# A change to a kernel

A Trainium2 kernel in raw Bass. Each change is traced through the code before it is run; then its result is given, and at the end why.

## The inputs

From the reference program:

~~~python
D_MODEL = 1024
BATCH = 1
SEQ = 512
DEPTH = 2
GRID_W = 64
CTX_LEN = 256
EPS = 1e-6
ROPE_THETA = 10000.0
Q_BLOCK = 128
A_HEADS = 8
A_NOPE = 64
A_ROPE = 32
A_V = 64
A_QK = A_NOPE + A_ROPE
KV_LORA = 256
Q_LORA = 768
A_WIDTH = A_HEADS * A_V
B_HEADS = 4
B_DK = 64
B_DV = 128
B_KW = B_HEADS * B_DK
B_WIDTH = B_HEADS * B_DV
GATE_RANK = 16
GATE_TAU = 16.0
CHUNK = 64
C_HEADS = 16
C_HD = 64
C_WIDTH = C_HEADS * C_HD
WIN_ROWS = 8
WIN_COLS = 16
EVEN_SPLITS = (Q_LORA, KV_LORA, A_ROPE, A_WIDTH, B_KW, B_KW, B_WIDTH, 2 * GATE_RANK, B_WIDTH)
EVEN_IN = sum(EVEN_SPLITS)
ODD_IN = 4 * C_WIDTH
N_EVEN = (DEPTH + 1) // 2
N_ODD = DEPTH // 2
HEAD_DIM = 64
N_HEADS_MOBA = 8
N_HEADS_DIL = 8
N_HEADS_EVEN = N_HEADS_MOBA + N_HEADS_DIL
EVEN_WIDTH = N_HEADS_EVEN * HEAD_DIM
MOBA_BLOCK = 256
MOBA_TOPK = 3
MOBA_Q_CHUNK = 32
DIL_PAIRS = ((128, 1), (512, 4), (2048, 16))
N_HEADS_DIFF = 8
DIFF_HEAD_DIM = 64
DIFF_WIDTH = N_HEADS_DIFF * 2 * DIFF_HEAD_DIM
DIFF_Q_BLOCK = 128
def setup_inputs(seed=0):
    out = dict(first_inputs(seed))
    for name, value in second_inputs(seed + 1).items():
        if name != "x":
            out[name + "_2"] = value
    return out
def setup_inputs(seed=0):
    import zlib
    import numpy as np
    out = dict(_drawn_inputs(seed))
    spreads = {}
    factors = {'norm_g': 2.777,
     'ev_q_norm': 8.0,
     'ev_w_uq': 3.455,
     'ev_kv_norm': 8.0,
     'ev_q_gain': 8.0,
     'ev_k_gain': 8.0,
     'ev_gate_b': 6.049,
     'ev_gla_norm': 5.365,
     'od_q_gain': 8.0,
     'od_k_gain': 8.0,
     'od_rpb': 8.0,
     'even_norm_2': 7.739,
     'odd_lambda_q1_2': 7.984,
     'odd_lambda_k1_2': 5.828,
     'odd_lambda_k2_2': 5.196,
     'odd_subln_2': 3.956,
     'ffn_conv_b_2': 8.0,
     'ffn_norm_2': 3.674}
    for name, (base, spread) in spreads.items():
        noise = np.random.default_rng([zlib.crc32(name.encode()), seed]).standard_normal(out[name].shape)
        drawn = base * np.exp(spread * noise) if base else spread * noise
        out[name] = jnp.asarray(drawn.astype(out[name].dtype))
    for name, factor in factors.items():
        out[name] = (out[name] * factor).astype(out[name].dtype)
    return out
~~~

## The kernel

This version passes the check below. Parts that the changes do not touch are left out, as marked.

~~~python
import math
from contextlib import ExitStack
import numpy as np
import concourse.bass as bass
from concourse import mybir
F32 = mybir.dt.float32
F32R = mybir.dt.float32r
ACT = mybir.ActivationFunctionType
ALU = mybir.AluOpType
AX = mybir.AxisListType
D, L, C = 1024, 512, 256
N = L + C
KC = D // 128
SLOTS, TILE = 8, 1024
D_FF = 2816
FC = D_FF // 128
EPS, DIFF_EPS = 1e-6, 1e-5
LAMBDA_INIT = 0.8 - 0.6 * math.exp(-0.3)
NEG = -3e38
UNIT_KV, UNIT_Q, UNIT_K = 8.0, 2.0 ** 19, 45.0
# ... lines 21 to 38 stand in the diff
                  ("gla_norm", 4), ("od_q_gain", 1), ("od_k_gain", 1), ("even_norm", 8), ("odd_norm", 8),
                  ("ffn_norm", 16), ("final_norm", 8), ("subln", 1), ("sel", 2), ("conv_w", 2 * 3 * 44), ("conv_b", 2 * 44)]:
    VEC[_name] = _at
    _at += _n
NVEC = _at
CON = {}
_at = 0
for _name, _n in [("ident", 128), ("pair_ones", 128), ("tri", 256), ("strict", 256), ("keep", 256),
                  ("rot_mla", 128), ("rot", 128), ("rope_mla", 1024), ("window", 64)]:
# ... lines 48 to 50 left out
def program(nc, tokens, cond, weights, vec, con, gate_w, rpb, late, lam_in, out):
    ctx = ExitStack()
    with ctx:
# ... lines 54 to 57 left out
        XT = sbuf("XT", KC * N)
        HT = sbuf("HT", KC * N)
        WT = sbuf("WT", SLOTS * TILE)
        SB = sbuf("SB", 53184 - 2 * KC * N - SLOTS * TILE)
        PS = ctx.enter_context(nc.psum_tensor("PS", [128, 8, 512], F32))
        sems = {}
        def sem(name):
            if name not in sems:
                sems[name] = ctx.enter_context(nc.semaphore(name))
            return sems[name]
# ... lines 68 to 73 left out
        def view(at, chunks, width, parts=128):
            return chunked(SB, at, chunks, width, parts)
        def hview(at, chunks, width, parts=128):
            return chunked(HT, at, chunks, width, parts)
        X = chunked(XT, 0, KC, N)
        H = hview(0, KC, N)
        H5 = hview(0, KC, L)
        W = chunked(WT, 0, SLOTS, TILE)
        con_at = area(NCON)
        vec_at = area(NVEC)
        MOD = SB[:, area(96):top[0]].rearrange("p (c s) -> p c s", s=2)
        MG = SB[:, area(32):top[0]].rearrange("p (c s) -> p c s", s=2)
        STAT = SB[:, area(64):top[0]]
        COND = SB[:, area(256):top[0]]
        ONES = SB[:, area(128):top[0]]
        EPSV = SB[:, area(16):top[0]]
        ATS = SB[:, area(64):top[0]]
        NIL = EPSV[:, 4:5]
        BIG = (top[0] + 7) // 8 * 8
        assert BIG + 28768 <= 53184 - 2 * KC * N - SLOTS * TILE, BIG
        def con_(name, n, off=0, parts=128):
            return SB[0:parts, con_at + CON[name] + off:con_at + CON[name] + off + n]
        def vec_(name, i=0, parts=128):
            if isinstance(i, int):
                return SB[0:parts, vec_at + VEC[name] + i:vec_at + VEC[name] + i + 1]
            return SB[0:parts, bass.ds(i + (vec_at + VEC[name]), 1)]
        IDENT = con_("ident", 128)
        def over(name, tensor, at, shape):
            return nc.alloc_sbuf_tensor_at(name, shape, F32R, offset=placed[tensor] + 4 * at)
        H_HI = over("H_HI", "SB", BIG + 15360, [128, KC, L])
        H_LO = over("H_LO", "HT", 0, [128, KC, L])
# ... lines 105 to 110 stand in the diff
        W_SPLIT = over("W_SPLIT", "SB", BIG + 19456, [128, 2, 2, TILE])
        PROJ = view(BIG, EV_CHUNKS, N)
        TMP = BIG + EV_CHUNKS * N
        QH = hview(0, 8, N, 96)
        KH = view(BIG + GQ * N, 8, N, 96)
        V1 = view(BIG, 6, 512)
        GLOG = hview(0, 6, 512)
        GVT = hview(3072, 6, 512)
        KTM = view(TMP, 6, 256)
        KDEC = view(TMP + 1536, 6, 256)
        QT = view(TMP + 3072, 2, N)
        KT = view(TMP + 4608, 2, N)
        ATT = view(TMP + 6144, 2, 512)
        ST = view(TMP + 7168, 6, 256)
        OT = view(BIG + GV * N, 4, N)
        def tiles(name, n, body):
            g0 = FIRST_TILE[name]
# ... lines 128 to 177 left out
        def project_pe(pe, name, n, src, k, ntok, m=128, ready=None):
# ... lines 179 to 184 left out
            def body(q, s, rnd, slot):
                pe.wait_ge(sem(f"w_ready{slot}"), (rnd + 1) * 16)
# ... lines 187 to 192 left out
                for c in range(k):
                    if ready and isinstance(q, int) and 8 * q + s == 0:
                        pe.wait_ge(sem(ready[0]), ready[1] + c + 1)
                    for b, lo, hi in halves(ntok):
                        bank = s if banks == 8 else 2 * (s % 4) + b
                        last = pe.matmul(PS[0:m, bank, 0:hi - lo], W[:, slot, c * 128:c * 128 + m],
                                         src[:, c, lo:hi], start=(c == 0), stop=(c == k - 1))
                last.then_inc(sem("tile_used"), 1)
            tiles(name, n, body)(pe)
        class Modulation:
            def __init__(self, k, bank, turned_bank, row):
                self.k, self.bank, self.turned_bank, self.row = k, bank, turned_bank, row
                self.t0 = ADA_TILE[k] if k < 4 else FIRST_TILE["ada1"] + 4 * (k - 4)
                self.chunk = 4 * ADA[k]
# ... lines 207 to 222 stand in the diff
                if self.k == 3:
                    pe.wait_ge(sem("mod_added"), 3)
                for b in range(4):
                    last = pe.matmul(PS[:, self.turned_bank, 2 * b:2 * b + 2], self.row[:, b * 128:b * 128 + 128],
                                     SB[:, vec_at + VEC["sel"]:vec_at + VEC["sel"] + 2], start=True, stop=True)
                last.then_inc(sem("ada_turned"), 1)
            def added(self, v):
                v.wait_ge(sem("ada_turned"), self.k + 1)
                at = vec_at + VEC["ada_b"] + self.chunk
                v.tensor_tensor(MOD[:, self.chunk:self.chunk + 4, :], PS[:, self.turned_bank, 0:8].rearrange("p (c s) -> p c s", s=2),
                                SB[:, at:at + 4].unsqueeze(2).broadcast_to([128, 4, 2]), ALU.add).then_inc(sem("mod_added"), 1)
# ... lines 234 to 253 left out
        def late_hi_act(act, name):
            h0 = split_at[name][0]
            prev = LATE_NORMS[name][1]
            for c in range(KC):
                act.wait_ge(sem("evac_dve"), evacuated(prev)[1] + c + 1)
                act.activation(H_HI[:, c, :], X[:, c, 0:L], ACT.Identity, bias=NIL, scale=gain_late(name, c)).then_inc(sem("h_hi"), 1)
        def late_squares_act(act, name):
            k = 8 * list(LATE_NORMS).index(name)
            for c in range(KC):
# ... lines 263 to 265 left out
                act.activation(XSQ[c % 2], pieces(X[:, c, 0:L]), ACT.Square).then_inc(sem("squared"), 1)
# ... lines 267 to 277 left out
            pe.matmul(PS[:, 7, :], ONES, XSUM, start=True, stop=True).then_inc(sem("summed"), 1)
        def late_rs_act(act, name):
            i = norm(LATE_NORMS[name][0], 0)[0]
            act.wait_ge(sem("summed"), i + 1)
            act.activation(XRS, pieces(PS[:, 7, :]), ACT.Ln, bias=EPSV[:, 0:1], scale=1.0 / D).then_inc(sem("rs_log"), 1)
            act.wait_ge(sem("rs_log"), i + 1)
            act.activation(XRS, XRS, ACT.Exp, scale=-0.5).then_inc(sem("rs_ready"), 1)
        def residual_split_dve(v, name, add):
            h0 = split_at[name][0]
            for c in range(KC + 1):
                if c < KC:
                    add(c)
                if c >= 1:
                    v.wait_ge(sem("h_hi"), h0 + c)
                    v.scalar_tensor_tensor(H_LO[:, c - 1, :], X[:, c - 1, 0:L], gain_late(name, c - 1), H_HI[:, c - 1, :].bitcast(F32),
                                           ALU.mult, ALU.subtract).then_inc(sem("h_lo"), 1)
# ... lines 294 to 297 left out
        def split_w_act(act, name, take, before=None):
            g0, (h0, w0, n) = FIRST_TILE[name], split_at[name]
            def body(q, s, rnd, slot):
# ... lines 301 to 306 left out
                act.wait_ge(sem(f"w_ready{slot}"), (rnd + 1) * 16)
                if t is None or t >= 2:
                    act.wait_ge(sem("tile_used"), q * 8 + (g0 + s - 1))
                elif t == 0:
                    before(act)
                act.activation(W_SPLIT[:, s % 2, 0, :], W[:, slot, :], ACT.Copy).then_inc(sem("w_hi"), 1)
# ... lines 313 to 321 left out
        def split_w_pool(g, name):
            h0, w0, n = split_at[name]
            def body(q, s, rnd, slot):
                g.wait_ge(sem("w_hi"), q * 8 + (w0 + s + 1))
                g.tensor_tensor(W_SPLIT[:, s % 2, 1, :], W[:, slot, :], W_SPLIT[:, s % 2, 0, :].bitcast(F32), ALU.subtract)\
                 .then_inc(sem("w_lo"), 1)
            tiles(name, n, body)(g)
        def low_w_dve(v, name, t, slot):
            w0 = split_at[name][1]
            v.wait_ge(sem("w_hi"), w0 + t + 1)
            v.tensor_tensor(W_SPLIT[:, t % 2, 1, :], W[:, slot, :], W_SPLIT[:, t % 2, 0, :].bitcast(F32), ALU.subtract)\
# ... lines 333 to 361 stand in the diff
                early = name == "ev_in" and isinstance(q, int)
                if early and 8 * q + s < 3:
                    return
                act.wait_ge(sem(f"w_ready{slot}"), (rnd + 1) * 16)
                for h in range(2):
                    if isinstance(q, int) and w0 + 8 * q + s == 0:
                        pass
                    elif h == 0:
                        act.wait_ge(sem("half_used"), q * 8 + (w0 + s))
                    else:
                        act.wait_ge(sem("tile_used"), q * 8 + (g0 + s))
                    act.activation(W_HALF[:, h, 0, :], W[:, slot, h * 512:h * 512 + 512], ACT.Copy)\
# ... lines 374 to 380 left out
        def split_halves_pool(g, name, n):
            w0 = half_at[name]
            def body(q, s, rnd, slot):
                for h in range(2):
# ... lines 385 to 388 left out
                    g.tensor_tensor(W_HALF[:, h, 1, :], W[:, slot, h * 512:h * 512 + 512],
                                    W_HALF[:, h, 0, :].bitcast(F32), ALU.subtract).then_inc(sem("half_lo"), 1)
            tiles(name, n, body)(g)
        def project_halves_pe(pe, name, n, ntok, first=None):
# ... lines 393 to 398 left out
            def body(q, s, rnd, slot):
# ... lines 400 to 405 left out
                for h in range(2):
                    pe.wait_ge(sem("half_lo"), q * 16 + (2 * (w0 + s) + h + 1))
# ... lines 408 to 416 left out
                    last.then_inc(sem("tile_used" if h else "half_used"), 1)
            tiles(name, n, body)(pe)
        def project_split_pe(pe, name):
# ... lines 420 to 423 left out
            def body(q, s, rnd, slot):
# ... lines 425 to 429 left out
                if t == 7:
                    pe.wait_ge(sem("rs_log"), i + 1)
# ... lines 432 to 438 left out
                last.then_inc(sem("tile_used"), 1)
            tiles(name, n, body)(pe)
        def result(s, ntok, m=128):
            if ntok == L:
                return PS[0:m, s, :]
            return PS[0:m, 2 * (s % 4):2 * (s % 4) + 2, :].rearrange("p b n -> p (b n)")[:, 0:N]
        def evac_act(act, name, n, dst, ntok, m=128):
            g0 = FIRST_TILE[name]
            def body(q, s, rnd, slot):
                if s % 2 == 0:
                    act.wait_ge(sem("tile_used"), q * 8 + (g0 + s + 1))
# ... lines 450 to 452 left out
        def evac_dve(v, name, n, dst, ntok, m=128):
            g0 = FIRST_TILE[name]
            def body(q, s, rnd, slot):
                if s % 2:
                    if name == "ev_in" and isinstance(q, int) and 8 * q + s < 3:
                        v.wait_ge(sem("ev_early"), s + 1)
                    else:
                        v.wait_ge(sem("tile_used"), q * 8 + (g0 + s + 1))
                    v.tensor_copy(dst[:, q * 8 + s, 0:ntok], result(s, ntok, m)).then_inc(sem("evac_dve"), 1)
            tiles(name, n, body)(v)
        def residual_one(v, name, ntok, gate):
            g0 = FIRST_TILE[name]
            def add(t):
                v.wait_ge(sem("tile_used"), g0 + t + 1)
# ... lines 467 to 489 left out
        def norm_act(act, name, src, sq, chunks, ntok, width, eps, rs, ready):
# ... lines 491 to 497 left out
            act.wait_ge(sem("summed"), i + 1)
            act.activation(rs, result(0, ntok), ACT.Ln, bias=EPSV[:, eps:eps + 1], scale=1.0 / width).then_inc(sem("rs_log"), 1)
            act.wait_ge(sem("rs_log"), i + 1)
            act.activation(rs, rs, ACT.Exp, scale=-0.5).then_inc(sem("rs_ready"), 1)
# ... lines 502 to 508 left out
                    last.then_inc(sem("summed"), 1)
        def norm_pe(pe, name, sq, chunks, ntok):
            norm_some_pe(pe, name, sq, range(chunks), chunks, ntok)
        def norm_dve(v, name, src, dst, chunks, ntok, rs, gain):
            i, c0 = norm(name, chunks)
            v.wait_ge(sem("rs_ready"), i + 1)
            for c in range(chunks):
# ... lines 516 to 518 left out
                last.then_inc(sem("normed"), 1)
# ... lines 520 to 523 left out
        def wait_normed(eng, name):
            eng.wait_ge(sem("normed"), normed_at(name) + norm_no[name][1])
        def shift_split_dve(v, name, layer):
            for c in range(KC):
                v.wait_ge(sem("normed"), normed_at(name) + c + 1)
# ... lines 529 to 535 left out
        def shift_split_act(act, layer, some=range(KC)):
            for c in some:
                act.wait_ge(sem("shifted"), layer * KC + c + 1)
                act.activation(HN_HI[:, c, :], H[:, c, :], ACT.Copy).then_inc(sem("h_hi"), 1)
        class Projected:
# ... lines 541 to 557 left out
            def pe(self, pe):
                pe.wait_ge(sem("evac_act"), after(self.prev)[0])
                for t in range(24):
# ... lines 561 to 571 left out
                    if t < 16:
# ... lines 573 to 584 left out
                        last.then_inc(sem("tile_used"), 1)
                    else:
# ... lines 587 to 604 left out
                        last.then_inc(sem("tile_used"), 1)
                    if 4 <= t < 20:
                        r = t - 4
                        pe.wait_ge(sem("qk_raw"), self.raw0 + r + 1)
                        if r < 2:
                            pe.wait_ge(sem("rs_log"), self.i + 1)
# ... lines 611 to 613 left out
            def act(self, act, before=None):
                for t in range(26):
# ... lines 616 to 619 left out
                    if t == 4:
                        late_rs_act(act, self.name)
                        act.wait_ge(sem("col_summed"), self.k + 1)
                        act.activation(self.RC, PS[:, 5, 0:4], ACT.Ln, bias=EPSV[:, 0:1], scale=1.0 / D).then_inc(sem("rc_log"), 1)
                        act.wait_ge(sem("rc_log"), self.k + 1)
                        act.activation(self.RC, self.RC, ACT.Exp, scale=-0.5).then_inc(sem("rc_ready"), 1)
                    if t < 24:
                        act.wait_ge(sem(f"w_ready{(self.g0 + t) % SLOTS}"), ((self.g0 + t) // SLOTS + 1) * 16)
                        if t >= 2 or self.early:
                            act.wait_ge(sem("tile_used"), self.g0 + t - 1)
                        elif t == 0:
                            before(act)
                        act.activation(W_SPLIT[:, t % 2, 0, :], W[:, (self.g0 + t) % SLOTS, :], ACT.Copy).then_inc(sem("w_hi"), 1)
                    k = t - 2
                    if 0 <= k < 16:
                        act.wait_ge(sem("tile_used"), self.g0 + k + 1)
                        act.activation(QKE[:, k, :], PS[:, k % 6, :], ACT.Copy).then_inc(sem("qk_raw"), 1)
                    if k in (19, 23):
                        half = (k - 16) // 4
                        act.wait_ge(sem("rc_ready"), self.k + 1)
                        for tb in range(4):
                            if tb < 3:
                                act.wait_ge(sem("v_ready"), 6 * self.k + 3 * half + tb + 1)
                            else:
                                act.wait_ge(sem("tile_used"), self.g0 + k + 1)
                            act.activation(VTE[:, tb, half * 512:half * 512 + 512], PS[:, self.value_bank(half, tb), :], ACT.Identity,
                                           bias=NIL, scale=self.RC[:, tb:tb + 1]).then_inc(sem("v_out"), 1)
# ... lines 647 to 650 left out
            def turned(self, v, r):
# ... lines 652 to 655 left out
                v.tensor_tensor(self.T1[:, r % 2, :], x, self.CS, ALU.mult).then_inc(sem("qk_cos"), 1)
                v.wait_ge(sem("qk_turned"), self.turn0 + r + 1)
                v.tensor_tensor(self.T2[:, r % 2, :], PS[:, 6 + r % 2, :], self.SN, ALU.mult).then_inc(sem("qk_sin"), 1)
# ... lines 659 to 661 left out
            def dve(self, v, add):
# ... lines 663 to 668 left out
                for t in range(2, 24):
                    self.low(v, t)
                    if t == 4:
                        v.wait_ge(sem("rs_ready"), self.i + 1)
                        v.wait_ge(sem("late_in"), 32)
                        v.tensor_tensor(pieces(self.CS), pieces(std[1]), XRS, ALU.mult).then_inc(sem("tables"), 1)
                        v.tensor_tensor(pieces(self.SN), pieces(std[2]), XRS, ALU.mult).then_inc(sem("tables"), 1)
# ... lines 676 to 684 left out
        class Latent:
# ... lines 686 to 706 left out
            def tile(self, pe, i):
                bank = 2 * (i % 2)
                if i < 8:
                    t = self.uq + i
                    pe.wait_ge(sem(f"w_ready{t % SLOTS}"), (t // SLOTS + 1) * 16)
# ... lines 712 to 720 left out
                    last.then_inc(sem("tile_used"), 1)
# ... lines 722 to 724 left out
                if u == 0:
                    pe.wait_ge(sem(f"w_ready{t % SLOTS}"), (t // SLOTS + 1) * 16)
# ... lines 727 to 736 left out
                last.then_inc(sem("tile_used" if u == 3 else "k_projected"), 1)
            def k_projected(self, eng, j):
                if j % 4 == 3:
                    eng.wait_ge(sem("tile_used"), self.ukv + j // 4 + 1)
# ... lines 741 to 763 left out
            def value(self, pe, b):
                t = self.ukv + 2
                if b == 0:
                    pe.wait_ge(sem(f"w_ready{t % SLOTS}"), (t // SLOTS + 1) * 16)
# ... lines 768 to 773 left out
                last.then_inc(sem("tile_used" if b == 5 else "v_projected"), 1)
# ... lines 775 to 812 left out
            def factor(self, act, n):
# ... lines 814 to 818 left out
                if n < 4:
                    eps, scale, unit = EPSV[:, 0:1], 1.0 / parts, NIL
                elif n < 12:
                    eps, scale, unit = NIL[0:parts], 1.0 / UNIT_Q, EPSV[0:parts, 9:10]
                else:
                    eps, scale, unit = EPSV[0:parts, 7:8], 1.0 / parts / UNIT_K, EPSV[0:parts, 10:11]
                act.activation(rs, self.wide(4, parts), ACT.Ln, bias=eps, scale=scale).then_inc(sem("hd_log"), 1)
                act.wait_ge(sem("hd_log"), n + 1)
                act.activation(rs, rs, ACT.Exp, bias=unit, scale=-0.5).then_inc(sem("hd_rs"), 1)
            def act(self, act):
# ... lines 829 to 837 left out
                for i in range(19):
                    if i < 8:
# ... lines 840 to 844 left out
                        act.wait_ge(sem("tile_used"), self.uq + i + 1)
                        act.activation(QH[:, i, :], self.wide(2 * (i % 2), 96), ACT.Copy).then_inc(sem("q_out"), 1)
                        if i == 1:
# ... lines 848 to 850 left out
                            for k in range(2):
                                act.activation(self.SQ[96:97, k, :], self.wide(6, 128)[96:97, :], ACT.Identity, bias=EPSV[96:97, 5:6],
                                               scale=96 * EPS / 768).then_inc(sem("lat_eps"), 1)
                    if i == 2:
                        act.wait_ge(sem("lat_summed"), 2)
                        act.activation(self.RKV, self.wide(6, 128), ACT.Ln, bias=EPSV[:, 6:7], scale=1.0 / 256 / UNIT_KV).then_inc(sem("kv_log"), 1)
                        act.activation(self.RC, PS[:, 7, 300:306], ACT.Ln, bias=EPSV[:, 6:7], scale=1.0 / 256 / UNIT_KV).then_inc(sem("kv_log"), 1)
                        act.wait_ge(sem("kv_log"), 2)
                        act.activation(self.RKV, self.RKV, ACT.Exp, bias=EPSV[:, 8:9], scale=-0.5).then_inc(sem("kv_rs"), 1)
                        act.activation(self.RC, self.RC, ACT.Exp, bias=EPSV[:, 8:9], scale=-0.5).then_inc(sem("kv_rs"), 1)
# ... lines 861 to 864 left out
                    if 4 <= i < 8:
                        act.wait_ge(sem("gla_gated"), 1)
                        for h in (2 * (i - 4), 2 * (i - 4) + 1):
                            act.activation(KH[64:96, h, :], PROJ[64:96, KROPE, :], ACT.Copy).then_inc(sem("krope_in"), 1)
# ... lines 869 to 871 left out
                                act.wait_ge(sem("tile_used"), self.ukv + 3)
# ... lines 873 to 884 left out
            def normed(self, v, n):
# ... lines 886 to 930 left out
        class Heads:
            made = []
            normed = rotated = 0
# ... lines 934 to 956 left out
            def pool(self, g):
                def body(i):
# ... lines 959 to 966 left out
                    for j in range(self.ring):
                        x = self.src[:, i * self.ring + j, 0:self.ntok]
                        if self.rope:
# ... lines 970 to 974 left out
                            g.tensor_tensor(self.T1[:, j, :], x[:, 0:L], self.rope[1], ALU.mult).then_inc(sem("h_cos"), 1)
# ... lines 976 to 997 left out
            def act(self, act):
                if self.ones is None:
                    return
                def body(i):
                    peeled = isinstance(i, int) and i == 0
                    for j in range(self.ring):
# ... lines 1004 to 1007 left out
                        act.activation(self.RS[:, j, :], ps, ACT.Ln, bias=EPSV[0:self.parts, self.ln[0]:self.ln[0] + 1],
                                       scale=self.ln[1]).then_inc(sem("h_log"), 1)
                    for j in range(self.ring):
                        act.wait_ge(sem("h_log"), i * self.ring + (self.n0 + j + 1))
                        act.activation(self.RS[:, j, :], self.RS[:, j, :], ACT.Exp, scale=-0.5).then_inc(sem("h_rs"), 1)
# ... lines 1013 to 1079 left out
        class Pairs:
# ... lines 1081 to 1224 left out
            def act(self, act):
                for s in range(self.S + self.lag + 2):
# ... lines 1227 to 1230 left out
                    if self.gate is None and s - self.lag - 1 in self.final:
# ... lines 1232 to 1236 left out
                        act.activation(self.RT[:, 0:hi - lo], PS[:, 7, 0:hi - lo], ACT.Copy).then_inc(sem("at_rows"), 1)
            def maxima(self, v, s):
                for a in range(2):
# ... lines 1240 to 1242 left out
                    v.tensor_reduce(self.least(s, a), self.score_ps(s, a), AX.X, ALU.max, negate=True).then_inc(sem("at_masked"), 1)
            def masked(self, v, s):
# ... lines 1245 to 1256 left out
                for a in range(2):
# ... lines 1258 to 1260 left out
                    v.tensor_tensor_reduce(out=self.SM[:, a, 0:w], in0=PS[:, self.bank(s, a), 0:w], in1=self.mask(u, a, t),
                                           scale=-self.scale, scalar=ATS[:, 8 + a:9 + a] if n > 512 else -NEG,
# ... lines 1263 to 1307 left out
        class Differences(Pairs):
# ... lines 1309 to 1362 left out
            def copies_act(self, act, s):
# ... lines 1364 to 1367 left out
                act.activation(self.PT[:, s % 2, 0:b1 * 128], PS[:, 4, 0:b1 * 128], ACT.Copy).then_inc(sem("at_by_act"), 1)
            def act(self, act):
                for s in range(self.S + self.lag + 4):
# ... lines 1371 to 1376 left out
                    if s - self.lag - 3 in self.final:
# ... lines 1378 to 1381 left out
                        act.activation(self.RT, PS[:, 5, :], ACT.Ln, scale=1.0 / (128 * (1 - LAMBDA_INIT) ** 2)).then_inc(sem("df_log"), 1)
                        act.wait_ge(sem("df_log"), u + 1)
                        act.activation(self.RT, self.RT, ACT.Exp, scale=-0.5).then_inc(sem("df_rs"), 1)
# ... lines 1385 to 1388 left out
            def blend(self, v, s):
# ... lines 1390 to 1393 left out
                v.scalar_tensor_tensor(r, self.small(16, s, 0), NLAM, self.small(32, s, 1), ALU.mult, ALU.mult).then_inc(sem("df_ratio"), 1)
                v.wait_ge(sem("df_ratio"), s + 1)
                v.scalar_tensor_tensor(self.p(s, 0), self.p(s, 1), r, self.p(s, 0), ALU.mult, ALU.add).then_inc(sem("df_blended"), 1)
            def dve(self, v):
                for s in range(self.S + self.lag + 4):
                    if s < self.S:
                        self.masked(v, s)
                    if 0 <= s - 1 < self.S:
                        self.blend(v, s - 1)
                        if s - 1 in self.final:
# ... lines 1404 to 1407 left out
                            v.scalar_tensor_tensor(ATS[:, 48 + 4 * (u % 2):52 + 4 * (u % 2)], ATS[:, at:at + 4], 128 * DIFF_EPS,
                                                   ATS[:, at:at + 4], ALU.mult, ALU.mult).then_inc(sem("df_levelled"), 1)
                    if s - self.lag - 3 in self.final:
                        u = self.final.index(s - self.lag - 3)
                        v.wait_ge(sem("df_rs"), u + 1)
                        v.scalar_tensor_tensor(self.dest(self.units[u][0]), PS[:, 6 + u % 2, :], vec_("subln"), self.RT,
                                               ALU.mult, ALU.mult).then_inc(sem("at_out"), 1)
# ... lines 1415 to 1461 left out
        LAMS = SB[:, BIG + 24064:BIG + 24064 + 256]
# ... lines 1463 to 1465 left out
                             mask=causal_mask(lambda u: 0), values_in=qkv_df.values, sm_at=PE_AT + 5120, rt_at=PE_AT + 6144, sq_at=PE_AT + 6656, wide=512)
        G = view(BIG, FC, L)
        ACC = view(BIG + 12288, 4, L)
        SG = view(BIG + 14336, 2, L)
        UT = view(BIG + 27136, 2, L)
        RS = SB[:, BIG + 11264:BIG + 11264 + N]
        def gain_mod(layer):
            return lambda c, b: MG[:, 8 * layer + c, b:b + 1]
# ... lines 1474 to 1480 stand in the diff
        @block.sync
        def _(sp):
            sp.dma_start(COND, cond).then_inc(sem("cond_in"), 16)
# ... lines 1484 to 1495 stand in the diff
                with sp.Fori(r0, r1) as r:
                    for s in range(SLOTS):
# ... lines 1498 to 1504 stand in the diff
                    sp.wait_ge(sem("at_masked"), att_od.b["masked"] + 2 * att_od.final[u - 2] + 2)
                for a in range(2):
                    k = 2 * (u % 2) + a
                    sp.dma_start(BIAS[:, k, :], rpb[2 * u + a]).then_inc(sem(f"rpb_in{k}"), 16)
            att_od.wait(sp)
            sp.dma_start(MASKS, late[:, 0:2560].rearrange("p (k n) -> p k n", k=2)).then_inc(sem("late_in"), 16)
            sp.dma_start(ROPE, late[:, 2560:3584]).then_inc(sem("late_in"), 16)
            sp.dma_start(LAMS, lam_in).then_inc(sem("lam_in"), 16)
            df_round = FIRST_TILE["df_in"] // SLOTS + 1
            weights_until(od_round, df_round)
            weights_until(df_round, TILES // SLOTS)
            for g in range(TILES // SLOTS * SLOTS, TILES):
                sp.wait_ge(sem("tile_used"), g + 1 - SLOTS)
                sp.dma_start(W[:, g % SLOTS, :], weights[g]).then_inc(sem(f"w_ready{g % SLOTS}"), 16)
            for c in range(0, KC, 2):
                sp.wait_ge(sem("normed"), normed_at("n_fin") + c + 2)
                sp.dma_start(out[:, c:c + 2, :], H5[:, c:c + 2, :]).then_inc(sem("stored"), 16)
            sp.wait_ge(sem("stored"), KC // 2 * 16)
        @block.gpsimd
        def _(g):
            g.memset(ONES, 1.0).then_inc(sem("ones_set"), 1)
            g.memset(EPSV[:, 0:1], EPS).then_inc(sem("ones_set"), 1)
            g.memset(EPSV[:, 1:2], DIFF_EPS).then_inc(sem("ones_set"), 1)
            g.memset(EPSV[:, 2:3], 64 * EPS).then_inc(sem("ones_set"), 1)
            g.memset(EPSV[:, 3:4], 96 * EPS).then_inc(sem("ones_set"), 1)
            g.memset(NIL, 0.0).then_inc(sem("ones_set"), 1)
            for at, value in [(5, 96 * EPS * EPS), (6, EPS / UNIT_KV), (7, EPS / UNIT_K), (8, -0.5 * math.log(UNIT_KV)),
                              (9, -0.5 * math.log(UNIT_Q)), (10, -0.5 * math.log(UNIT_K))]:
                g.memset(EPSV[:, at:at + 1], value).then_inc(sem("ones_set"), 1)
# ... lines 1534 to 1552 left out
        def _(pe):
# ... lines 1554 to 1560 left out
            last.then_inc(sem("summed"), 1)
# ... lines 1562 to 1573 left out
            wait_projected(pe, "ev_in")
# ... lines 1575 to 1636 left out
                    last.then_inc(sem("updates"), 1)
# ... lines 1638 to 1650 left out
            pe.wait_ge(sem("evac_dve"), evacuated("ev_out")[1] + 5)
# ... lines 1652 to 1665 left out
            def ffn_pe(l):
                project_split_pe(pe, f"up{l}")
                wait_projected(pe, f"up{l}")
                def body(q, s, rnd, slot):
# ... lines 1670 to 1679 left out
                    last.then_inc(sem("tile_used"), 1)
# ... lines 1681 to 1698 left out
        def _(act):
            chain = Chain(act, "act_chain")
            act.wait_ge(sem("cond_in"), 16)
            act.activation(COND, COND, ACT.Silu).then_inc(sem("cond_silu"), 1)
            act.preload_act_table_set("natural_log_exp_and_others")
            act.wait_ge(sem("ones_set"), 12)
            for c in range(KC):
                if c % 2 == 0:
                    act.wait_ge(sem(f"x_in{c // 2}"), 16)
# ... lines 1708 to 1716 stand in the diff
                act.activation(H[:, c, 0:L], H[:, c, 0:L], ACT.Identity, bias=MOD[:, c, 0:1], scale=MG[:, c, 0:1])\
                   .then_inc(sem("shifted"), 1)
                act.wait_ge(sem("shifted"), c + 1)
                act.wait_ge(sem("ctx_shifted"), c + 1)
                act.activation(HN_HI[:, c, :], H[:, c, :], ACT.Copy).then_inc(sem("h_hi"), 1)
            START_MOD[1].copied(act)
            START_MOD[2].copied(act)
            first_hi(act, 0, 0)
# ... lines 1725 to 1729 left out
            START_MOD[3].copied(act)
# ... lines 1731 to 1734 left out
            def take_ev(q, s):
                if s % 2 == 0:
                    if isinstance(q, int) and 8 * q + s < 3:
                        act.wait_ge(sem("ev_early"), s + 1)
                    else:
                        act.wait_ge(sem("tile_used"), q * 8 + (FIRST_TILE["ev_in"] + s + 1))
                    act.activation(PROJ[:, q * 8 + s, :], result(s, N), ACT.Copy).then_inc(sem("evac_act"), 1)
# ... lines 1742 to 1747 left out
            act.activation(G6, G6, ACT.Ln, bias=1.0).then_inc(sem("softplus"), 1)
# ... lines 1749 to 1779 left out
            def take_od(name, dst, ntok):
                def take(q, s):
                    if s % 2 == 0:
                        act.wait_ge(sem("tile_used"), q * 8 + (FIRST_TILE[name] + s + 1))
                        act.activation(dst[:, q * 8 + s, 0:ntok], result(s, ntok), ACT.Copy).then_inc(sem("evac_act"), 1)
# ... lines 1785 to 1797 left out
            def ffn_act(l):
                def body(q, s):
# ... lines 1800 to 1806 left out
                    act.activation(ACC[:, s % 4, :], UT[:, s % 2, :], ACT.Identity, bias=bb, scale=w2).then_inc(sem("conv_tap"), 1)
# ... lines 1808 to 1811 left out
                def down(q, s, rnd, slot):
                    act.wait_ge(sem(f"w_ready{slot}"), (rnd + 1) * 16)
                    act.wait_ge(sem("tile_used"), q * 8 + (FIRST_TILE[f"down{l}"] + s - 1))
                    act.activation(W_SPLIT[:, s % 2, 0, :], W[:, slot, :], ACT.Copy).then_inc(sem("w_hi"), 1)
                    act.wait_ge(sem("acted"), q * 8 + (FC * l + s + 1))
                    act.activation(G_HI[:, s % 2, :], G[:, q * 8 + s, :], ACT.Copy).then_inc(sem("g_hi"), 1)
# ... lines 1818 to 1823 left out
            act.activation(STAT[:, 28:30], STAT[:, 26:28], ACT.Exp).then_inc(sem("lam_exp"), 1)
# ... lines 1825 to 1828 left out
            norm_act(act, "n_fin", X, H5, KC, L, D, 0, RS[:, 0:L], "down1")
        @block.vector
        def _(v):
            chain = Chain(v, "dve_chain")
            v.wait_ge(sem("vec_in"), 16)
            def gain_of(l, lo, n):
                at = vec_at + VEC["norm_g"] + 8 * l + lo
                return v.scalar_tensor_tensor(MG[:, 8 * l + lo:8 * l + lo + n, :], MOD[:, 24 * l + 8 + lo:24 * l + 8 + lo + n, :], 1.0,
                                              SB[:, at:at + n].unsqueeze(2).broadcast_to([128, n, 2]), ALU.add, ALU.mult)
            for n, (a, b) in enumerate([(0, 1), (2, 3), (0, 2), (4, 5), (0, 4), (6, 7), (0, 6)]):
                v.wait_ge(sem("squared"), b + 1)
                if n:
                    v.wait_ge(sem("sq_added"), n)
                v.tensor_tensor(H[:, a, :], H[:, a, :], H[:, b, :], ALU.add).then_inc(sem("sq_added"), 1)
# ... lines 1843 to 1849 stand in the diff
                gain_of(0, 4 * part, 4).then_inc(sem("gain_in"), 1)
                v.wait_ge(sem("gain_in"), part + 1)
                for c in range(4 * part, 4 * part + 5):
                    if c < 4 * part + 4:
                        v.wait_ge(sem("normed"), c + 1)
                        v.tensor_scalar(H[:, c, L:N], H[:, c, L:N], MG[:, c, 1:2], MOD[:, c, 1:2], ALU.mult, ALU.add)\
                         .then_inc(sem("ctx_shifted"), 1)
                    if c > 4 * part:
                        v.wait_ge(sem("h_hi"), c)
                        v.tensor_tensor(HN_LO[:, c - 1, :], H[:, c - 1, :], HN_HI[:, c - 1, :].bitcast(F32), ALU.subtract)\
                         .then_inc(sem("h_lo"), 1)
            evac_dve(v, "ev_in", EV_CHUNKS, PROJ, N)
            wait_projected(v, "ev_in")
# ... lines 1863 to 1872 left out
            for z in range(2):
# ... lines 1874 to 1882 left out
                v.tensor_tensor(KDEC[:, :, :], KDEC[:, :, :], KTM[:, :, :], ALU.mult).then_inc(sem("gla_qk"), 1)
# ... lines 1884 to 1901 left out
                    v.wait_ge(sem("updates"), 6 * z + n + 1)
# ... lines 1903 to 1936 left out
            def ffn_dve(l):
                name = f"up{l}"
                g0, d0, w0 = FIRST_TILE[name], ev_base[name][1], split_at[name][1]
                def conv(q, s):
# ... lines 1941 to 1951 left out
                    if s % 2:
                        v.wait_ge(sem("conved"), q * 8 + (44 * l + s + 1))
                        v.wait_ge(sem("gate_silu"), q * 4 + (FC * l + s // 2 + 1))
                        v.tensor_tensor(G[:, q * 4 + s // 2, :], a, SG[:, (s // 2) % 2, :], ALU.mult).then_inc(sem("acted"), 1)
                def scaled(q, s):
                    v.wait_ge(sem("tile_used"), q * 8 + (g0 + s + 1))
                    if not (isinstance(q, int) and 8 * q + s < 2):
                        v.wait_ge(sem("conved"), q * 8 + (44 * l + s - 1))
                    v.tensor_tensor(pieces(UT[:, s % 2, :]), pieces(PS[:, s, :]), XRS, ALU.mult).then_inc(sem("evac_dve"), 1)
                def body(q, s, rnd, slot):
# ... lines 1962 to 1967 left out
                    if t == 4:
                        v.wait_ge(sem("rs_ready"), norm(LATE_NORMS[name][0], 0)[0] + 1)
# ... lines 1970 to 1987 left out
            def down_one(l):
                def add(n):
                    if n < 7:
                        v.wait_ge(sem("down_done"), 7 * l + n + 1)
                    else:
                        v.wait_ge(sem("tile_used"), FIRST_TILE[f"down{l}"] + FC)
                    v.tensor_tensor(X[:, n, 0:L], PS[:, n, :], X[:, n, 0:L], ALU.add).then_inc(sem("evac_dve"), 1)
# ... lines 1995 to 2009 left out
            v.tensor_reduce(STAT[:, 26:28], P2[:, 0:2, :], AX.X, ALU.add).then_inc(sem("lam_dots"), 1)
# ... lines 2011 to 2022 left out
def _constants():
# ... lines 2024 to 2056 left out
    put("window", np.tile(np.where(inside, 0.0, NEG / 2).astype(np.float32), (2, 1)))
    late = np.zeros((128, 3584), np.float32)
# ... lines 2059 to 2066 left out
    inv = (1.0 / (np.float32(10000.0) ** (np.arange(32, dtype=np.float32) * np.float32(2) / np.float32(64)))).astype(np.float32)
    ang = np.arange(L, dtype=np.float32)[None] * inv[np.arange(128) % 32][:, None]
    late[:, 2560:2560 + L], late[:, 2560 + L:3584] = np.cos(ang), np.sin(ang)
    return con, late
def kernel(**inputs):
    import concourse.bacc as bacc
    from concourse.bass_utils import run_bass_kernel_spmd
    a = {k: np.asarray(v) for k, v in inputs.items()}
    def stream(w, name, cols=128, places=None):
        k, n = w.shape[0] // 128, w.shape[1] // cols
        t = w.reshape(k, 128, n, cols).transpose(2, 1, 0, 3)
# ... lines 2078 to 2084 stand in the diff
    krope, glr = np.zeros((D, 128), np.float32), np.zeros((D, 128), np.float32)
    krope[:, 64:96] = part[2]
    glr[:, 0:32] = part[7]
    stream(np.concatenate([part[0], part[1], krope, part[3], part[8], part[4], part[5], part[6], glr], axis=1), "ev_in",
           places=EV_TILE + [FIRST_TILE["ev_in"] + t for t in range(3, EV_CHUNKS)])
    ada = np.concatenate([a["ada_w"][0], a["ada_w"][1]], axis=1).reshape(4, 2, 128, 12, 512).transpose(3, 0, 2, 1, 4).reshape(12, 4, 128, TILE)
    for k, part_at in enumerate(ADA):
        first = ADA_TILE[k] if k < 4 else FIRST_TILE["ada1"] + 4 * (k - 4)
        weights[first:first + 4] = ada[part_at]
    stream(a["ev_w_uq"][0], "uq", 96)
# ... lines 2095 to 2097 left out
    dst = weights[FIRST_TILE["ukv"]:FIRST_TILE["ukv"] + 3].reshape(3, 128, 2, 512)
    dst[0, :, :, 0:256], dst[1, :, :, 0:256], dst[2] = keys[:, :, 0], keys[:, :, 1], vals
    stream(a["ev_w_out"][0], "ev_out")
    wo = a["od_w_in"][0]
    stream(wo[:, 0:D], "od_q")
    stream(wo[:, D:3 * D], "od_kv")
    stream(wo[:, 3 * D:], "od_z")
# ... lines 2105 to 2169 left out
~~~

## The check

Each version is built for the chip and then run in the instruction-level simulator with its race detector on. The run must end, and the outputs must be finite and agree with the reference within bounds. A version can fail by a data race, a semaphore race, a deadlock, NaN or inf, wrong values, a read of memory that it has not written, or a refusal by the build. The simulator fills memory that was never written with NaN and refuses most reads of bytes that still belong to an earlier tile.

## Change 1, to the kernel above

~~~diff
--- before.py
+++ after.py
@@ -21,18 +21,19 @@
 QLAT, KVLAT, KROPE, ZA, ZB, GQ, GK, GV, GLR = 0, 6, 8, 9, 13, 17, 19, 21, 25
 EV_CHUNKS = 26
 ADA = [2, 0, 3, 1, 4, 5, 6, 7, 8, 9, 10, 11]
-STREAM = [("ada0", 16), ("ev_in", EV_CHUNKS), ("ada1", 32), ("uq", 8), ("ukv", 3), ("ev_out", 8),
+STREAM = [("ada0", 8), ("ev_in", EV_CHUNKS - 3), ("ada1", 32), ("uq", 8), ("ukv", 3), ("ev_out", 8),
           ("od_q", 8), ("od_kv", 16), ("od_z", 8), ("od_out", 8),
           ("e2_in", 24), ("e2_out", 8), ("up0", 2 * FC), ("down0", FC),
           ("df_in", 24), ("df_out", 8), ("up1", 2 * FC), ("down1", FC)]
-ADA_TILE = [0, 4, 8, 13]
-EV_TILE = [12, 17, 18]
 FIRST_TILE = {}
 _at = 0
 for _name, _n in STREAM:
     FIRST_TILE[_name] = _at
     _at += _n
 TILES = _at
+FIRST_TILE["ev_in"] -= 3
+ADA_TILE = [TILES, TILES + 4, 0, 4]
+EV_TILE = [TILES + 8, TILES + 9, TILES + 10]
 VEC = {}
 _at = 0
 for _name, _n in [("ada_b", 48), ("norm_g", 16), ("q_norm", 6), ("kv_norm", 2), ("q_gain", 1), ("k_gain", 1),
@@ -105,6 +106,8 @@
         HN_HI = over("HN_HI", "SB", BIG + 20480, [128, KC, N])
         HN_LO = over("HN_LO", "HT", 0, [128, KC, N])
         W_FIRST = over("W_FIRST", "SB", BIG + 18 * N, [128, 3, 2, TILE])
+        RS0 = SB[:, BIG + 1024:BIG + 1024 + N]
+        RAW = view(BIG + 2048, 11, TILE)
         W_HALF = over("W_HALF", "SB", BIG + 26624, [128, 2, 2, TILE // 2])
         G_HI = over("G_HI", "HT", KC * L, [128, 2, L])
         G_LO = over("G_LO", "HT", KC * L + 2 * L, [128, 2, L])
@@ -207,16 +210,24 @@
             def pe(self, pe):
                 for j in range(4):
                     t = self.t0 + j
-                    pe.wait_ge(sem(f"w_ready{t % SLOTS}"), (t // SLOTS + 1) * 16)
+                    if self.k < 2:
+                        w = RAW[:, 4 * self.k + j, :]
+                        pe.wait_ge(sem(f"raw_in{4 * self.k + j}"), 16)
+                    else:
+                        w = W[:, t % SLOTS, :]
+                        pe.wait_ge(sem(f"w_ready{t % SLOTS}"), (t // SLOTS + 1) * 16)
                     if self.k >= 5 and j == 0:
                         pe.wait_ge(sem("mod_added"), self.k)
                     for c in (2 * j, 2 * j + 1):
                         at = 32 * (c % 4)
                         last = pe.matmul(PS[at:at + 32, self.bank, :], COND[:, 32 * c:32 * c + 32],
-                                         W[:, t % SLOTS, (c % 2) * 512:(c % 2) * 512 + 512], start=(c < 4), stop=(c >= 4))
-                    last.then_inc(sem("tile_used"), 1)
+                                         w[:, (c % 2) * 512:(c % 2) * 512 + 512], start=(c < 4), stop=(c >= 4))
+                    last.then_inc(sem("raw_used" if self.k < 2 else "tile_used"), 1)
             def copied(self, act):
-                act.wait_ge(sem("tile_used"), self.t0 + 4)
+                if self.k < 2:
+                    act.wait_ge(sem("raw_used"), 4 * self.k + 4)
+                else:
+                    act.wait_ge(sem("tile_used"), self.t0 + 4)
                 act.activation(self.row, PS[:, self.bank, :], ACT.Copy).then_inc(sem("ada_copied"), 1)
             def turned(self, pe):
                 pe.wait_ge(sem("ada_copied"), self.k + 1)
@@ -333,29 +344,25 @@
              .then_inc(sem("w_low"), 1)
         half_at = {"ev_in": 0, "od_q": EV_CHUNKS, "od_kv": EV_CHUNKS + 8, "od_z": EV_CHUNKS + 24}
         def first_hi(act, t, h):
-            act.wait_ge(sem(f"w_ready{EV_TILE[t] % SLOTS}"), (EV_TILE[t] // SLOTS + 1) * 16)
-            act.activation(W_FIRST[:, t, 0, h * 512:h * 512 + 512], W[:, EV_TILE[t] % SLOTS, h * 512:h * 512 + 512], ACT.Copy)\
+            act.wait_ge(sem(f"raw_in{8 + t}"), 16)
+            act.activation(W_FIRST[:, t, 0, h * 512:h * 512 + 512], RAW[:, 8 + t, h * 512:h * 512 + 512], ACT.Copy)\
                .then_inc(sem("half_hi"), 1)
         def first_lo(g, t, h):
             g.wait_ge(sem("half_hi"), 2 * t + h + 1)
-            g.tensor_tensor(W_FIRST[:, t, 1, h * 512:h * 512 + 512], W[:, EV_TILE[t] % SLOTS, h * 512:h * 512 + 512],
+            g.tensor_tensor(W_FIRST[:, t, 1, h * 512:h * 512 + 512], RAW[:, 8 + t, h * 512:h * 512 + 512],
                             W_FIRST[:, t, 0, h * 512:h * 512 + 512].bitcast(F32), ALU.subtract).then_inc(sem("half_lo"), 1)
         def first_pe(pe, t, h):
-            pe.wait_ge(sem("half_lo"), 2 * t + 1)
+            pe.wait_ge(sem("half_lo"), 2 * t + h + 1)
             for c in range(4 * h, 4 * h + 4):
                 if t == 0:
                     pe.wait_ge(sem("h_lo"), c + 1)
-                if h == 0 and c == 3:
-                    pe.wait_ge(sem("half_lo"), 2 * t + 2)
                 hi, lo = (W_FIRST[:, t, k, c * 128:c * 128 + 128] for k in range(2))
                 for b, at, end in halves(N):
                     dst = PS[:, 2 * t + b, 0:end - at]
                     pe.matmul(dst, hi, HN_HI[:, c, at:end], start=(c == 0), stop=False)
                     pe.matmul(dst, hi, HN_LO[:, c, at:end], start=False, stop=False)
                     last = pe.matmul(dst, lo, HN_HI[:, c, at:end], start=False, stop=(c == KC - 1))
-                if c == 2:
-                    last.then_inc(sem("half_used"), 1)
-            last.then_inc(sem("ev_early" if h else "tile_used"), 1)
+            last.then_inc(sem("ev_early" if h else "half_used"), 1)
         def split_halves_act(act, name, n, take):
             g0, w0 = FIRST_TILE[name], half_at[name]
             def body(q, s, rnd, slot):
@@ -1474,7 +1481,7 @@
         def gain_vec(name, off=0):
             aps = [vec_(name, off + c) for c in range(8 if name not in ("q_norm", "kv_norm") else (6 if name == "q_norm" else 2))]
             return lambda c, b: aps[c]
-        START_MOD = [Modulation(k, (6, 7, 6, 6)[k], (0, 1, 7, 7)[k], SB[:, BIG + 512 * k:BIG + 512 * k + 512]) for k in range(4)]
+        START_MOD = [Modulation(k, (6, 7, 6, 6)[k], (0, 1, 7, 7)[k], SB[:, BIG + 512 * (k % 2):BIG + 512 * (k % 2) + 512]) for k in range(4)]
         GLA_MOD = [[Modulation(4 + 4 * z + k, 7, 7, PROJ[:, GLR, 0:512]) for k in range(4)] for z in range(2)]
         GWB = SB[0:33, TMP:TMP + 512]
         block = ctx.enter_context(nc.Block())
@@ -1484,12 +1491,16 @@
             sp.dma_start(SB[:, vec_at:vec_at + NVEC], vec).then_inc(sem("vec_in"), 16)
             for c in range(0, KC, 2):
                 sp.dma_start(X[:, c:c + 2, :], tokens[:, c:c + 2, :]).then_inc(sem(f"x_in{c // 2}"), 16)
+            for k in range(9):
+                sp.dma_start(RAW[:, k, :], weights[TILES + k]).then_inc(sem(f"raw_in{k}"), 16)
             for s in range(SLOTS):
                 sp.dma_start(W[:, s, :], weights[s]).then_inc(sem(f"w_ready{s}"), 16)
-            for g in range(SLOTS, 3 * SLOTS):
-                sp.wait_ge(sem("tile_used"), g + 1 - SLOTS)
-                sp.dma_start(W[:, g % SLOTS, :], weights[g]).then_inc(sem(f"w_ready{g % SLOTS}"), 16)
-                if g == 20:
+            for k in range(9, 11):
+                sp.dma_start(RAW[:, k, :], weights[TILES + k]).then_inc(sem(f"raw_in{k}"), 16)
+            for s in range(SLOTS):
+                sp.wait_ge(sem("tile_used"), s + 1)
+                sp.dma_start(W[:, s, :], weights[SLOTS + s]).then_inc(sem(f"w_ready{s}"), 16)
+                if s == 1:
                     sp.dma_start(SB[:, con_at:con_at + NCON], con).then_inc(sem("con_in"), 16)
                     sp.dma_start(GWB, gate_w).then_inc(sem("con_in"), 16)
             def weights_until(r0, r1):
@@ -1498,7 +1509,7 @@
                         sp.wait_ge(sem("tile_used"), r * SLOTS + (s + 1 - SLOTS))
                         sp.dma_start(W[:, s, :], weights[r * SLOTS + s]).then_inc(sem(f"w_ready{s}"), 16)
             od_round = FIRST_TILE["od_out"] // SLOTS + 1
-            weights_until(3, od_round)
+            weights_until(2, od_round)
             turn_vo.wait(sp)
             for u in range(8):
                 if u >= 2:
@@ -1708,9 +1719,9 @@
                 act.activation(H[:, c, :], X[:, c, :], ACT.Square).then_inc(sem("squared"), 1)
             START_MOD[0].copied(act)
             act.wait_ge(sem("summed"), 1)
-            act.activation(RS, result(2, N), ACT.Ln, bias=EPSV[:, 0:1], scale=1.0 / D).then_inc(sem("rs_log"), 1)
+            act.activation(RS0, result(2, N), ACT.Ln, bias=EPSV[:, 0:1], scale=1.0 / D).then_inc(sem("rs_log"), 1)
             act.wait_ge(sem("rs_log"), 1)
-            act.activation(RS, RS, ACT.Exp, scale=-0.5).then_inc(sem("rs_ready"), 1)
+            act.activation(RS0, RS0, ACT.Exp, scale=-0.5).then_inc(sem("rs_ready"), 1)
             def modulated(c):
                 act.wait_ge(sem("normed"), c + 1)
                 act.wait_ge(sem("gain_in"), c // 4 + 1)
@@ -1843,7 +1854,7 @@
             v.wait_ge(sem("rs_ready"), 1)
             for part in range(2):
                 for c in range(4 * part, 4 * part + 4):
-                    v.tensor_tensor(H[:, c, :], X[:, c, :], RS, ALU.mult).then_inc(sem("normed"), 1)
+                    v.tensor_tensor(H[:, c, :], X[:, c, :], RS0, ALU.mult).then_inc(sem("normed"), 1)
                 START_MOD[2 * part].added(v)
                 START_MOD[2 * part + 1].added(v)
                 v.wait_ge(sem("mod_added"), 2 * part + 2)
@@ -2078,7 +2089,7 @@
         for i in range(n):
             at = places[i] if places else FIRST_TILE[name] + i
             weights[at].reshape(128, 8, 128)[:, 0:k, 0:cols] = t[i]
-    weights = np.zeros((TILES, 128, TILE), np.float32)
+    weights = np.zeros((TILES + 11, 128, TILE), np.float32)
     wi = a["ev_w_in"][0]
     at = np.cumsum([0, 768, 256, 32, 512, 256, 256, 512, 32, 512])
     part = [wi[:, at[i]:at[i + 1]] for i in range(9)]
~~~

### Trace

1. The hunks in order.
 - Layout: `STREAM` has ada0 at 8 and ev_in at 23. `FIRST_TILE["ev_in"] -= 3`. `ADA_TILE` is [TILES, TILES+4, 0, 4], and `EV_TILE` lies past TILES.
 - New SBUF views `RS0` and `RAW`.
 - `Modulation.pe` and `copied`: k<2 uses RAW, `raw_in*` and `raw_used`.
 - `first_hi`, `first_lo`, `first_pe`: RAW as source, changed waits, `half_used` moved to the end of half 0, `tile_used` dropped.
 - `START_MOD` rows become two instead of four.
 - SP: RAW loads, one hand-written refill round, con load at s==1, `weights_until(2, ...)`.
 - ACT and DVE: RS becomes RS0.
 - Host: 11 weight tiles past `TILES`.

2. Tile numbers. Tiles 0-7 are the modulations k=2 and k=3. ev_in follows at 8 in the stream, so `FIRST_TILE["ev_in"]` is 5 and its tile t>=3 sits at 5+t, from 8 to 30. ada1 is at 31. The old total was 329 and the new one is 318, 11 less. The side tiles are 318..328: ada k=0 at 318-321, k=1 at 322-325, ev 0-2 at 326-328. RAW index k loads `weights[TILES + k]`, so k=0 takes RAW 0-3, k=1 takes RAW 4-7 and ev t takes RAW 8+t. This matches `4 * self.k + j` and `8 + t`. The host array `(TILES + 11, ...)` covers 328. The DRAM declaration is in lines left out, so its shape is not settled on the page.

3. Does `tile_used` still count tiles? PE adds 4 for k=2, 4 for k=3, and nothing in `first_pe`. After ev tile 3 the count is 9, and consumers wait for g0+s+1 = 5+3+1 = 9. After ev tile 25 it is 31 = 5+26, and ada1 begins at 31. The counts agree, and tiles 0-2 are taken through `ev_early` in both evacuations.

4. Slot and round of ev tile 3: tile 8, slot 0, round 1, wait value 32. SP writes `weights[SLOTS + s]` into slot s after `tile_used >= s+1`, the second 16 on `w_ready0`. The first refill for slot 7 waits for 8, the end of k=3. The loop then starts at r=2: tile 16 waits for 9, and tile 8 raises it to 9. A middle trip, r=10, s=3, loads tile 83 after tile_used 76, which is tile 75. The slots line up. Splits by ACT and Pool are also finished then, because PE waits on `half_lo` before the matmul that raises `tile_used`.

5. Later rounds. od_out is at 114, so od_round is 15 and the loop loads through tile 119. od_z is 106-113, all loaded before `turn_vo.wait(sp)`. Could the last trip deadlock? Tile 119 waits for tile_used 112, which is od_z index 5; formerly index 2 was enough. od_z is projected in one `tiles` loop whose weights are all in reach, so nothing printed makes index 5 depend on SP's later bias loads. The placing of that loop is in lines left out. The tail `range(TILES // SLOTS * SLOTS, TILES)` is 312..317, with waits 305..310, and is consistent.

6. Space, in words past BIG: rows 0-1024, RS0 1024-1792, RAW 2048-13312, W_FIRST 13824-19968, GWB 19968-20480, HN_HI 20480-26624, W_HALF 26624-28672. None overlap. The old RS, at 11264, would have lain inside RAW 9; both ACT lines and the DVE line now name RS0, so the printed readers agree with the writer.

7. PROJ covers 0-19968, so the evacuations overwrite the rows, RS0, RAW and W_FIRST. Chunk 0 (words 0-768) is written by ACT after `ev_early` 1. PE gives that only after `h_lo` 8. DVE's part 1 gives that after `added(2)` and `added(3)` and after every RS0 read. The rows, RS0 and RAW 0-7 are therefore finished. RAW 8-10 lie under chunks 10 to 17. Those wait for `tile_used`, hence for `half_lo` beyond 6, hence for both ACT and Pool reads. W_FIRST lies under chunks 18 and up, after `first_pe` on in-order PE. This overlap closes.

8. Row sharing: k=0 and k=2 share words 0-512. Can `copied(2)` overwrite row 0 before `turned(0)` reads it? ACT waits only for `tile_used >= 4`, which is k=2's matmuls. The Trainium skill says matmuls start and complete in program order, so `turned(0)` before `pe(2)` on PE closes this. PE's call order is in omitted lines. But `pe(2)` opens bank 6, which k=0 filled and ACT's `copied(0)` reads; `pe` has no wait for that. The printed PE wait that protects it is `ada_copied >= k+1` in `turned`, which suggests `turned(0)` comes first. For k=1 and k=3, `pe(3)` reuses bank 6 after `copied(2)`, so `turned(2)` precedes it. `added` counts `ada_turned` in order, so `turned(1)` is earlier too, and `copied(3)` waits for `tile_used` 8. The k=0/k=2 pair rests on that inference and is the weakest point.

9. `first_pe` waits. Half h of tile t needs `half_lo` 2t+h+1, exactly the count after Pool's subtraction for it. The removed wait at c==3 for 2t+2 guarded the release of the W slot through `tile_used`, and half 1's reads of Pool's second half; RAW is not refilled, and half 1 now waits for 2t+2 itself, so nothing needs it. `half_used` rises once per tile, three in all. Then `split_halves_act` for t=3 waits half_used 3 and tile_used 8, both reachable. With 23 more the total is 26, and od_q starts at `half_at` 26.

10. PSUM banks. `first_pe` t=0 writes banks 0 and 1, which held `turned(0)` and `turned(1)`; `h_lo` 1 follows `mod_added` 2. t=2 writes banks 4 and 5, which ACT read for Ln; normalisation came after that. Neither line moved.

11. Start-up. SP issues RAW 0-8, W 0-7, RAW 9-10 with no waits, so every early operand arrives. Its first wait, tile_used 1, comes from `pe(2)`, which needs loaded data and the ACT copies. The con load comes after tile_used 2, into con_at and GWB, which nothing above touches. ACT waits raw_used 4, 8, then tile_used 4, 8, in PE's order of work. No cycle appears.

12. Operands and semaphores. RAW is a slice of SB made by the same `chunked` helper as W, read by PE, ACT and Pool from SBUF, which is legal. Twelve semaphore names are added; the total in use cannot be formed. Each `raw_in` takes one DMA of 16, so no wait can be met by another's increment.

13. Weighing. Counts, slots, spans and splits all agree. The riskiest access is `copied(2)` over row 0, closed by `turned(0)` standing ahead of `pe(2)`, as bank 6 suggests. The residual risks are that unseen order, the DRAM declaration and the semaphore total. The forecast is a pass.

Verdict before the run: it passes the check (chance of passing: 80 in 100).

### Result

The version passed the check.

## Why change 1 passed

A near version failed with a data race:

~~~text
RaceCondition: Single-core race (core 0)
WRITE(SB) without proper synchronization with prior op WRITE(SB) that updates raw_in9 to 16, but this WRITE only waited on raw_in9 >= 0. The prior op is SDMA packets on HWDGE queue of SP (qSPDynamicHW) engines 0,1,2,3,4,5,6,7,8,9,10,11,12,13,14,15 (#23 on engine 0).
Prior Instruction I-84 :  SP DMACopy out=[dt.float32@SB_set+14768:[[32704, 128], [1, 1024]]] in=[dt.float32@weights_set+42860544:[[1024, 128], [1, 1024]]] queue=qSPDynamicHW mode=Copy oob_is_err=True cce_op=AluOpType.bypass single_packet=False ant_dge_precooked=True  update:S[raw_in9]+=16
[cut]
~~~

From that version to this one:

~~~diff
--- before.py
+++ after.py
@@ -107,4 +107,5 @@
         HN_LO = over("HN_LO", "HT", 0, [128, KC, N])
         W_FIRST = over("W_FIRST", "SB", BIG + 18 * N, [128, 3, 2, TILE])
+        RS0 = SB[:, BIG + 1024:BIG + 1024 + N]
         RAW = view(BIG + 2048, 11, TILE)
         W_HALF = over("W_HALF", "SB", BIG + 26624, [128, 2, 2, TILE // 2])
@@ -1481,5 +1482,5 @@
             aps = [vec_(name, off + c) for c in range(8 if name not in ("q_norm", "kv_norm") else (6 if name == "q_norm" else 2))]
             return lambda c, b: aps[c]
-        START_MOD = [Modulation(k, (6, 7, 6, 6)[k], (0, 1, 7, 7)[k], SB[:, BIG + 512 * k:BIG + 512 * k + 512]) for k in range(4)]
+        START_MOD = [Modulation(k, (6, 7, 6, 6)[k], (0, 1, 7, 7)[k], SB[:, BIG + 512 * (k % 2):BIG + 512 * (k % 2) + 512]) for k in range(4)]
         GLA_MOD = [[Modulation(4 + 4 * z + k, 7, 7, PROJ[:, GLR, 0:512]) for k in range(4)] for z in range(2)]
         GWB = SB[0:33, TMP:TMP + 512]
@@ -1719,7 +1720,7 @@
             START_MOD[0].copied(act)
             act.wait_ge(sem("summed"), 1)
-            act.activation(RS, result(2, N), ACT.Ln, bias=EPSV[:, 0:1], scale=1.0 / D).then_inc(sem("rs_log"), 1)
+            act.activation(RS0, result(2, N), ACT.Ln, bias=EPSV[:, 0:1], scale=1.0 / D).then_inc(sem("rs_log"), 1)
             act.wait_ge(sem("rs_log"), 1)
-            act.activation(RS, RS, ACT.Exp, scale=-0.5).then_inc(sem("rs_ready"), 1)
+            act.activation(RS0, RS0, ACT.Exp, scale=-0.5).then_inc(sem("rs_ready"), 1)
             def modulated(c):
                 act.wait_ge(sem("normed"), c + 1)
@@ -1854,5 +1855,5 @@
             for part in range(2):
                 for c in range(4 * part, 4 * part + 4):
-                    v.tensor_tensor(H[:, c, :], X[:, c, :], RS, ALU.mult).then_inc(sem("normed"), 1)
+                    v.tensor_tensor(H[:, c, :], X[:, c, :], RS0, ALU.mult).then_inc(sem("normed"), 1)
                 START_MOD[2 * part].added(v)
                 START_MOD[2 * part + 1].added(v)
~~~

The easiest break was the first norm's factor landing on a tile still being loaded. `RAW = view(BIG + 2048, 11, TILE)` puts RAW 9 at words 11264 to 12288 past BIG, and the old `RS` covers 11264 to 12032.

In the near version the ACT `Ln` wrote `RS` after waiting on `summed`, with no wait on `raw_in9`. The message reports exactly such a write: the prior op is the DMA that raises `raw_in9` to 16, and the later WRITE "only waited on raw_in9 >= 0". Its source offset, 42860544 / 131072 = 327, is TILES + 9. The later instruction is cut off, but of the lines that differ only the two ACT writes of `RS` fall inside RAW 9, and the `Ln` is the first of them.

The passing version writes `RS0 = SB[:, BIG + 1024:BIG + 1024 + N]`, words 1024 to 1792, between the rows and RAW. Both ACT lines and the DVE line use it. The old rows took words 0 to 2048, so `512 * (k % 2)` confines them to 0 to 1024 and frees that space.

The rule comes from the message and agrees with the Trainium skill's DMA page: only the full completion count shows that the data has landed.

The trace in hindsight. The forecast was right. Step 6 decided it: it puts the old RS inside RAW 9, which the near version's race confirms, and finds RS0 clear of it, which the pass bears out. Step 13 ranks the shared row above this.

Step 7 is false in "RAW 8-10 lie under chunks 10 to 17": words 10240 to 13312 over 768-word chunks are chunks 13 to 17. The conclusion stands.

Step 8 rests on a guess about PE's call order, step 5 on an omitted od_z loop, and steps 2 and 12 on an unseen declaration and semaphore total. The pass settles these for the checker; the chip was not run.

To carry over. When a new staging buffer is laid over scratch space, list every older view whose words fall inside it, and check that each early write there waits for the DMA's full count and for the last read of the staged data, or moves elsewhere. If it moves, check that its new words are free too.
